# A change to a kernel

A Trainium2 kernel in raw Bass. Each change is traced through the code before it is run; then its result is given, and at the end why.

## The inputs

From the reference program:

~~~python
D_MODEL = 1024
BATCH = 1
SEQ = 512
DEPTH = 1
DEC_BATCH = 8
DEC_SEQ = 4
PAST_LEN = 1024
PAGE_SIZE = 128
D_CONV = D_MODEL // 2
CONV_GROUPS = 8
CONV_W = 3
N_HEADS = 4
HEAD_DK = 64
HEAD_DV = 2 * HEAD_DK
D_ATTN = N_HEADS * HEAD_DV
D_MIX = D_CONV + D_ATTN
D_IN = 3 * D_CONV + 3 * D_ATTN
N_MEM = 256
MEM_HEADS = 4
MEM_DH = D_MODEL // MEM_HEADS
D_FF = 2816
FFN_W = 3
REL_BUCKETS = 32
REL_MAX_EXACT = 16
REL_MAX_DIST = 128
Q_BLOCK = 128
EPS = 1e-6
NEG = -1e30
kernel_name = "hymba_conv_diffattn_decoder_step"
~~~

The reference program's inputs, by name, type and shape:

~~~text
x_prompt: float32 [1, 512, 1024]
x_sample: float32 [8, 4, 1024]
mem_prompt: float32 [1, 256, 1024]
cache_k: float32 [1, 80, 128, 4, 128]
cache_v: float32 [1, 80, 128, 4, 128]
page_table: int32 [8, 8]
state_conv_mix: float32 [1, 8, 2, 512]
state_conv_ffn: float32 [1, 8, 2, 5632]
cache_mem_k: float32 [1, 8, 256, 4, 256]
cache_mem_v: float32 [1, 8, 256, 4, 256]
rel_bias: float32 [32, 4]
norm_mix_w: float32 [1, 1024]
w_in: float32 [1, 1024, 3072]
conv_mix_w: float32 [1, 3, 512]
conv_mix_b: float32 [1, 512]
lambda_q1: float32 [1, 64]
lambda_k1: float32 [1, 64]
lambda_q2: float32 [1, 64]
lambda_k2: float32 [1, 64]
subln_w: float32 [1, 128]
w_out: float32 [1, 1024, 1024]
norm_cross_w: float32 [1, 1024]
norm_mem_w: float32 [1, 1024]
w_cq: float32 [1, 1024, 1024]
w_ckv: float32 [1, 1024, 2048]
w_co: float32 [1, 1024, 1024]
norm_ffn_w: float32 [1, 1024]
w_up: float32 [1, 1024, 5632]
conv_ffn_w: float32 [1, 3, 5632]
conv_ffn_b: float32 [1, 5632]
w_down: float32 [1, 2816, 1024]
norm_final_w: float32 [1024]
~~~

## The kernel

This version passes the check below. Parts that the changes do not touch are left out, as marked.

~~~python
from contextlib import ExitStack
import numpy as np
import concourse.bass as bass
from concourse import mybir
F32 = mybir.dt.float32
F32R = mybir.dt.float32r
I32 = mybir.dt.int32
ALU = mybir.AluOpType
ACT = mybir.ActivationFunctionType
AX = mybir.AxisListType
P = 128
D_MODEL, SEQ, DEC_BATCH, DEC_SEQ, PAST, PAGE = 1024, 512, 8, 4, 1024, 128
D_CONV, HEADS, DK, DV, N_MEM, D_FF, BUCKETS = 512, 4, 64, 128, 256, 2816, 32
MEM_DH = D_MODEL // HEADS
EPS, NEG = 1e-6, -1e30
LAM_INIT = 0.2
KT = D_MODEL // P
CT = D_CONV // P
FT = D_FF // P
HALF_P, HALF_S = SEQ // 2, DEC_BATCH * DEC_SEQ // 2
HALF = HALF_P + HALF_S
TOK = 2 * HALF
BLOCK = [0, P, HALF + HALF_S, HALF + HALF_S + P]
NPAGES = PAST // PAGE
GROUPS, GB = 2, 4
SELF_UNITS = SEQ // P * HEADS
FFN_GROUPS = [range(0, 4), range(4, 8), range(8, 12), range(12, 16), range(16, 22)]
PAIRED = list(range(5, 20, 2))
DIST = 384
W_RING, W_HI_RING = 4, 3
C_PAGE_RING = 8
VEC_ROWS = 5 * KT + 3 * CT + CT + 1
V_MIX, V_CROSS, V_MEM, V_FFN, V_FINAL = 0, KT, 2 * KT, 3 * KT, 4 * KT
V_CW, V_CB, V_SUB = 5 * KT, 5 * KT + 3 * CT, 5 * KT + 4 * CT
def bucket_onehot():
    import math
    m = np.zeros((BUCKETS + 1, DIST), np.float32)
    for col in range(DIST):
        n = col - (P - 1)
        if n < 0:
            m[BUCKETS, col] = 1.0
            continue
        big = 16 + int(np.float32(np.log(np.float32(max(n, 1) / 16.0))) / np.float32(math.log(8.0)) * 16) if n >= 16 else n
        m[min(big, BUCKETS - 1), col] = 1.0
    return m
def row_columns():
    m = np.zeros((P, 5), np.float32)
    for r in range(P):
        if r % 32 < 16:
            m[r, (r % 32) // DEC_SEQ] = 1.0
        else:
            m[r, 4] = 1.0
    return m
OUT_AND_KEYS = [("out", n) for n in range(5)]
OUT_AND_KEYS += [("mem", 0), ("out", 5), ("mem", 1), ("out", 6), ("mem", 2), ("out", 7)]
OUT_AND_KEYS += [("mem", n) for n in range(3, KT)]
LAST_DOWN = f"down{len(FFN_GROUPS) - 1}"
def make_ffn_order():
    order = []
    for g, group in enumerate(FFN_GROUPS):
        for j, i in enumerate(group):
            beside = [(f"down{g - 1}", "add", n) for n in (2 * j, 2 * j + 1)] if g and j < 4 else []
            if i in PAIRED:
                q = PAIRED.index(i)
                order += [("prod", q, r) for r in (1, 2)] + beside[:1] + [("prod", q, r) for r in (5, 6)]
                order += beside[1:] + [("prod", q, r) for r in (7, 3, 4)]
            else:
                order += [("up", "gate", i), ("up", "up", i)] + beside
    return order + [(LAST_DOWN, "add", n) for n in range(KT)]
FFN_ORDER = make_ffn_order()
def make_tiles():
    tiles = []
    def add(phase, kind, i, weight, row0, rows, col):
        tiles.append(dict(phase=phase, kind=kind, i=i, weight=weight, row0=row0, kt=rows // P,
                          col=col, first=all(w["phase"] != phase for w in tiles), n=len(tiles)))
    for h in range(HEADS):
        add("in", "q", h, "w_in", 0, D_MODEL, 3 * D_CONV + h * P)
    for h in range(HEADS):
        add("in", "k", h, "w_in", 0, D_MODEL, 3 * D_CONV + 512 + h * P)
    for h in range(HEADS):
        add("in", "v", h, "w_in", 0, D_MODEL, 3 * D_CONV + 1024 + h * P)
    for c in range(CT):
        for j, kind in ((1, "gc"), (2, "u"), (0, "gb")):
            add("in", kind, c, "w_in", 0, D_MODEL, j * D_CONV + c * P)
    for phase, n in OUT_AND_KEYS:
        add(phase, "add" if phase == "out" else "mem", n, "w_out" if phase == "out" else "w_ckv", 0, D_MODEL, n * P)
    for n in range(KT):
        add("cq", "cq", n, "w_cq", 0, D_MODEL, n * P)
    for n in range(KT, 2 * KT):
        add("mem", "value", n - KT, "w_cv", 0, D_MODEL, 0)
    for n in range(KT):
        add("co", "add", n, "w_co", 0, D_MODEL, n * P)
    for phase, kind, i in FFN_ORDER:
        if phase == "prod":
            continue
        if phase == "up":
            add("up", kind, i, "w_up", 0, D_MODEL, i * P + (D_FF if kind == "up" else 0))
        else:
            group = FFN_GROUPS[int(phase[4:])]
            add(phase, "add", i, "w_down", group[0] * P, len(group) * P, i * P)
    return tiles
TILES = make_tiles()
TILE = {(t["phase"], t["kind"], t["i"]): t["n"] for t in TILES}
FIRST_BY_HALF, AFTER_IN = TILE["in", "gb", 0], TILE["out", "add", 0]
BY_HALF = range(FIRST_BY_HALF, AFTER_IN)
VALUES = range(TILE["mem", "value", 0], TILE["mem", "value", KT - 1] + 1)
FFN_FIRST = TILE[FFN_ORDER[0]]
PRODUCTS = [(q, r) for phase, q, r in FFN_ORDER if phase == "prod"]
BY_ACT, BY_DVE = (1, 5, 6, 4), (2, 7, 3)
ACT_LATER = [i for i in range(len(FFN_GROUPS[0]), FT) if i not in PAIRED and i < FFN_GROUPS[-1][4]]
def make_schedule():
    s = []
    def tile(phase, kind, i):
        s.append(("tile", TILE[phase, kind, i]))
    first, second, third = (TILE["in", "q", h] for h in range(3))
    s += [("apply", "in", 0)] + [("first_split", n, 0, 2) for n in (first, second, third)]
    s += [("part", n, 0) for n in (first, second, third)]
    for k in range(1, KT):
        s.append(("apply", "in", k))
        if k <= 3:
            s.append(("first_split", k - 1, 2, KT))
        s += [("part", n, k) for n in (first, second, third)[:3 if k < 4 else 2]]
    s += [("squares", k, "x") for k in range(KT)] + [("first_split", 3, 0, KT), ("norm", "in")]
    s += [("part", third, k) for k in range(4, KT)]
    tile("in", "q", 0)
    tile("in", "q", 1)
    tile("in", "q", 2)
    s += [("setup_2",), ("bias",)]
    tile("in", "q", 3)
    s += [("near",), ("q_blocks",), ("new_bias",)]
    def keys(g, kq):
        return [("k_score", g, kq, h) for h in range(HEADS)]
    beside = [keys(0, kq) for kq in range(4)]
    beside[3] += [("s_soft", 0), ("s_scale", 0)]
    beside.append([("s_turn", 0)])
    beside += [[("v_out", h - 1), ("s_pv", 0, h - 1)] for h in range(1, HEADS + 1)]
    tiles = [("in", kind, h) for kind in ("k", "v") for h in range(HEADS)] + [("in", "gc", 0)]
    for f, steps in zip(tiles, beside, strict=True):
        tile(*f)
        s.extend(steps)
    s += [("half_tile", TILE["in", "u", 0]), *keys(1, 0), ("s_new", 0), ("s_norm", 0)]
    tile("in", "u", 0)
    s += [("conv", 0, 0), ("conv", 0, 1)]
    units = [(i, h) for i in range(SEQ // P) for h in range(HEADS)]
    behind_scores = {t: [t] for t in range(len(units) + 1)}
    for t, step in ((1, ("conv", 0, 2)), (2, ("mix", 0)), (3, ("mix_lo", 0)), (4, ("s_scale", 1)), (5, ("s_turn", 1)), (6, ("conv", 1, 2)),
                    (8, ("mix", 1)), (8, ("p_lo", 0)), (9, ("mix_lo", 1)),
                    (12, ("conv", 2, 2)), (14, ("mix", 2)), (15, ("mix_lo", 2))):
        behind_scores[t].insert(0, step)
    for t, step in ((10, ("s_out", 0)), (11, ("s_out", 1)), (12, ("p_out", 1)), (15, ("p_out", 2))):
        behind_scores[t].append(step)
    at_end = {1: [("s_rows", 0)] + keys(1, 1), 2: keys(1, 2), 3: keys(1, 3) + [("s_soft", 1)],
              5: [("s_pv", 1, 0), ("conv", 1, 0), ("conv", 1, 1)], 6: [("s_pv", 1, 1)], 7: [("s_pv", 1, 2), ("p_out", 0)],
              8: [("s_pv", 1, 3), ("s_new", 1), ("s_norm", 1)], 9: [("s_rows", 1)],
              10: [("s_lo", 0)], 11: [("s_lo", 1), ("conv", 2, 0), ("conv", 2, 1)], 12: [("p_lo", 1)], 15: [("p_lo", 2)]}
# ... lines 156 to 170 left out
    def split_due():
        while parts_due:
            s.append(("split_hi", parts_due.pop()))
# ... lines 174 to 202 left out
        tile(phase, "add" if phase == "out" else "mem", n)
# ... lines 204 to 222 left out
    behind = [[] for _ in range(12)]
    late = [[] for _ in range(12)]
    scale = {}
    for g in range(GROUPS):
# ... lines 227 to 232 left out
        behind[soft + 1].append(("cs_turn", g))
        late[soft + 1].append(("cs_pv", g, 0))
        behind[soft + 2 + g] += [("cs_pv", g, 1), ("cs_copy", g)]
        late[soft + 2 + g].append(("cs_out", g))
    for j in range(12):
        if j < 8:
            s.append(("c_score", *units[j]))
        if j == 0:
            s.append(("cq_blocks",))
        if j == 8:
            s += behind.pop(8)
            behind.insert(8, [])
        if 1 <= j < 9:
            s.append(("c_turn", *units[j - 1]))
        fill = [("tile", TILE["mem", "value", j])] if j < 8 else [("c_pv", 2 * j - 16)]
        if j == 0:
            s += fill + behind[j]
        else:
            s += behind[j]
            if j < 8:
                s.append(("c_mix", *units[j]))
            if j > 8:
                s.append(("c_pv", 2 * j - 17))
            if j in scale:
                s.append(("cs_scale", scale[j]))
            s += fill + late[j]
            if j in (4, 8):
                s.append(("mv_split", j // 5))
        if j == 0:
            s.append(("c_mix", *units[0]))
    s.append(("c_pv", KT - 1))
    for n in range(KT):
        tile("co", "add", n)
        if n:
            s += [("apply", "up", n - 1), ("squares", n - 1, "x")]
    s += [("apply", "up", KT - 1), ("squares", KT - 1, "x"), ("sum_split", "up")]
    def split_next(n):
        return [("w_hi", n + 2)] if n + 2 < len(TILES) else [], [("w_lo", n + 2)] if n + 2 < len(TILES) else []
    s.append(("pair_load", 0))
    at = 0
    for j, (phase, kind, n) in enumerate(FFN_ORDER):
        if phase == LAST_DOWN:
            break
        if phase == "prod":
            q, r, i = kind, n, PAIRED[kind]
            s.append(("prod", q, r))
            if r == 2:
                s += [("pair_out", q, 1), ("pair_out", q, 2)]
            if r == 6:
                s += [("pair_out", q, 5), ("pair_out", q, 6)]
            if r == 3:
                s += [("pair_out", q, 7), ("pair_out", q, 3), ("up_in", i, 0), ("w_lo", late)]
            if r == 4:
                s += [("taps", i, 0), ("pair_out", q, 4), ("pair_load", q + 1), ("up_in", i, 1), ("taps", i, 1), ("gate", i)]
                s += [("sums", q + 1)] * (i + 2 in PAIRED) + [("act", i)]
            continue
        f = TILE[phase, kind, n]
        hi, lo = split_next(f)
        s.append(("tile", f))
        if phase != "up":
            q = FFN_ORDER[j - 1][1] if FFN_ORDER[j - 1][0] == "prod" else None
            if q is not None and FFN_ORDER[j - 1][2] == 6:
                late = f + 2
                s += hi + [("add", f)]
            else:
                s += hi + lo + [("add", f)]
                if q is not None:
                    s += [("pair_hi", q, 1), ("pair_split", q, 1)]
                if FFN_ORDER[j - 1][0] == "up":
                    i = FFN_ORDER[j - 1][2]
                    if i + 1 in PAIRED:
                        s.append(("pair_split", PAIRED.index(i + 1), 2))
                    s.append(("act", i))
            continue
        i, second = n, kind == "up"
        soon = PAIRED.index(i + 1) if i + 1 in PAIRED else None
        if not second and i == 0:
            s.append(("norm", "up"))
        s += hi + [("up_in", i, int(second))] + lo
        if second and soon is not None:
            s.append(("pair_split", soon, 0))
        if not second and 0 < i <= 4:
            s.append(("blend_lo", i - 1))
        s.append(("taps", i, int(second)))
        if not second and soon is not None:
            s += [("sums", soon)] * (soon == 0) + [("pair_hi", soon, 0), ("pair_hi", soon, 2)]
        if second:
            s.append(("gate", i))
            if i < 4:
                s.append(("blend", i))
            if i < len(FFN_GROUPS[0]) or i not in ACT_LATER:
                s.append(("act", i))
    s += [("half_tile", TILE[LAST_DOWN, "add", n]) for n in range(2)]
    for n in range(KT - 1):
        f = TILE[LAST_DOWN, "add", n]
        hi, lo = split_next(f)
        s += [("tile", f)] + hi + lo + [("add", f)]
        if 0 < n < KT - 1:
            s += [("squares", n - 1, "x"), ("apply", "final", n - 1)]
    s += [("last_half", 0, 0), ("squares", n, "x"), ("apply", "final", n), ("last_half", 0, 1)]
    s += [("last_half", 1, 0), ("final", 0), ("last_half", 1, 1), ("scale", 0), ("final", 1), ("scale", 1)]
    return s
SCHEDULE = make_schedule()
HALVED = {step[1] for step in SCHEDULE if step[0] == "half_tile"}
PARTS = {n: sum(step[:2] == ("part", n) for step in SCHEDULE) for n in range(len(TILES))}
FILLS = {
    "norm": ["S0", "S1"], "bias": ["T0"],
    "v_out": ["T0", "T1"],
    "p_score": ["S0", "S1"], "p_turn": ["T0"],
    "c_score": ["S1"],
    "c_turn": ["T0"],
    "cs_turn": ["S0"],
}
LAST_CUT = (0, HALF, TOK)
Y_PARTS = [(0, 4), (4, 7), (7, KT)]
def number_fills():
    count = dict(S0=0, S1=0, Y0=0, SB=0, T0=0, T1=0)
    out, held = [], {}
    def use(slot):
        count[slot] += 1
        return slot, count[slot] - 1
    for step in SCHEDULE:
        kind = step[0]
        uses = [use(slot) for slot in FILLS.get(kind, [])]
        if kind == "k_score":
            if step[3] == 0:
                held["k"] = use("SB" if step[1] and step[2] else "S0")
            uses = [held["k"]]
        if kind == "s_turn":
            uses = [use(slot) for slot in (("SB", "T0") if step[1] else ("T0", "T1"))]
        if step == ("norm", "in"):
            count["S0"] -= 1
            count["S1"] -= 1
            uses = [use("T0"), use("T1")]
        if kind == "norm" and step[1] == "mem":
            count["S1"] -= 1
# ... lines 369 to 391 left out
        if kind == "cs_pv":
            if step[2] == 0:
                held["cs"] = [use("S0"), use("T1")]
            uses = list(held["cs"])
        if kind == "cs_copy":
            uses = list(held["cs"])
        if kind == "cs_out":
            uses = [*held["cs"], use("T0"), use("T1")]
# ... lines 400 to 404 left out
NUMBERED = number_fills()
PAGE_GROUPS = [(step[1], "k" if step[0] == "k_score" else "v", step[2]) for step in SCHEDULE
               if (step[0] == "k_score" and step[3] == 0) or step[0] == "s_pv"]
PAGE_AREA = [0, 1, 2, 0, 1, 2, 0, 1] + [0, 1] * 4
PAGE_TURN = [PAGE_AREA[:j].count(area) for j, area in enumerate(PAGE_AREA)]
PAGE_LATER = [next((k for k in range(j + 1, len(PAGE_AREA)) if PAGE_AREA[k] == area), None)
              for j, area in enumerate(PAGE_AREA)]
def page_place(n):
    return PAGE_AREA[n // (2 * GB)], n % (2 * GB), PAGE_TURN[n // (2 * GB)]
def self_page(g, cache, kq, b, pg):
    first = PAGE_GROUPS.index((g, cache, kq)) * 2 * GB
    return first + (pg * GB + b if cache == "v" else 2 * b + pg)
def cross_page(g, cache, kt, b):
    return ((g * 2 + (cache == "v")) * 2 + kt) * GB + b
def build(nc, t):
    ctx = ExitStack()
    with ctx:
        sems = {}
        def sem(name):
            if name not in sems:
                sems[name] = ctx.enter_context(nc.semaphore(name))
            return sems[name]
        def sb(name, shape, dtype=F32, stack=ctx, side=None):
            return stack.enter_context(nc.sbuf_tensor(name, shape, dtype, side=side))
        early = ExitStack()
        w_raw = sb("w_raw", [P, W_RING, KT, P], F32, early)
        early.close()
        w_lo = sb("w_lo", [P, W_RING, KT, P], F32R)
        w_hi = sb("w_hi", [P, W_HI_RING, KT, P], F32R)
        x = sb("x", [P, KT, TOK])
# ... lines 435 to 438 left out
        vec = sb("vec", [P, VEC_ROWS])
        fvec = sb("fvec", [P, 8 * FT])
        eps = sb("eps", [P, 1])
        neg_lam = sb("neg_lam", [P, 1])
# ... lines 443 to 457 left out
        def lend(area, start, shape):
            n = int(np.prod(shape))
            v = area[:, start:start + n]
            if len(shape) == 1:
                return v
            names = " ".join(f"d{i}" for i in range(len(shape)))
            return v.rearrange(f"p ({names}) -> p {names}", **{f"d{i}": m for i, m in enumerate(shape)})
        normed = lend(norm_area, 0, (3, TOK))
        square = lend(norm_area, 3 * TOK, (2, TOK))
# ... lines 467 to 534 left out
        CONV = SEQ + 6 * DEC_BATCH
# ... lines 536 to 539 left out
        three = ExitStack()
        f_prefix = sb("f_prefix", [P, 2 * FT, 16], F32, three)
        f_state = sb("f_state", [P, 2 * FT, 18], F32, three)
        up_pad = sb("up_pad", [P, 2, 2, 2 + SEQ + 6 * DEC_BATCH], F32, three)
        conv = sb("conv", [P, 2, 2 + SEQ + 6 * DEC_BATCH], F32, three)
# ... lines 545 to 555 left out
        proj = [ctx.enter_context(nc.psum_tensor(f"proj{i}", [P, 2, 512], F32)) for i in range(2)]
        score = ctx.enter_context(nc.psum_tensor("score", [P, 2, 512], F32))
        bank = {"S0": score[:, 0, :], "S1": score[:, 1, :], "Y0": proj[1][:, 0, :], "SB": proj[1][:, 1, :]}
        THIRD = TILE["in", "q", 2]
        def tile_banks(n):
            return score if n == THIRD else proj[n % 2]
        unit_bank = [proj[0][:, 0, 0:HALF], proj[0][:, 1, 0:HALF], proj[1][:, 0, 0:HALF]]
        for name in ("T0", "T1"):
            bank[name] = ctx.enter_context(nc.psum_tensor(name, [P, 512], F32))[:, :]
# ... lines 565 to 573 left out
        def page(n):
            area, at, _ = page_place(n)
            if area > 0:
                return (pages, more_pages)[area - 1][:, at * HEADS * DV:(at + 1) * HEADS * DV]
            rows = early_pages[at // GB][:, CT:KT, :].rearrange("p a b -> p (a b)")
            return rows[:, at % GB * HEADS * DV:(at % GB + 1) * HEADS * DV]
        def wait_page(eng, n):
            area, at, turn = page_place(n)
            eng.wait_ge(sem(f"slot_landed{area}_{at}"), 16 * (turn + 1))
        def wait_cross_page(eng, n):
            eng.wait_ge(sem(f"slot_landed0_{n % C_PAGE_RING}"), 16 * (PAGE_AREA.count(0) + n // C_PAGE_RING + 1))
        def wait_full(eng, use):
            eng.wait_ge(full[use[0]], use[1] + 1)
        def wait_empty(eng, use):
            if use[1] > 0:
                eng.wait_ge(free[use[0]], use[1])
        def wait_taken(eng, slot, n):
            eng.wait_ge(free[slot], n + 1)
        def wait_tile_out(eng, n):
            if n in VALUES:
                eng.wait_ge(sem("mv_out"), 2 * ((n - VALUES.start) // 4 + 1))
            elif n in BY_HALF:
                eng.wait_ge(part_out, 2 * (n - FIRST_BY_HALF) + 2)
            else:
                gone = sum(len(tiles) for tiles in (BY_HALF, VALUES) if n >= tiles.stop)
                eng.wait_ge(tile_out[n % 2], (n - gone) // 2 + 1)
        def wait_product(eng, q, r):
            eng.wait_ge(part_done, len(BY_HALF) + PRODUCTS.index((q, r)) + 1)
        def wait_pair_out(eng, q, r):
            if r in BY_ACT:
                eng.wait_ge(sem("pair_copied"), len(BY_ACT) * q + BY_ACT.index(r) + 1)
            else:
                eng.wait_ge(part_out, 2 * len(BY_HALF) + len(BY_DVE) * q + BY_DVE.index(r) + 1)
        def wait_pair_lo(eng, q, part):
            eng.wait_ge(sem("pair_lo"), 3 * q + (0, 2, 1).index(part) + 1)
        def wait_up_in(eng, i, j):
            eng.wait_ge(sem("up_in"), 2 * i + 1 + j)
            if i in PAIRED:
                eng.wait_ge(sem("pair_scaled"), 2 * PAIRED.index(i) + j + 1)
            else:
                wait_tile_out(eng, TILE["up", ("gate", "up")[j], i])
        def wait_acts_free(eng, i):
            if i < KT:
                eng.wait_ge(tile_done, TILE["co", "add", KT - 1] + 1)
            else:
                g = next(g for g, group in enumerate(FFN_GROUPS) if i - KT in group)
                eng.wait_ge(tile_done, TILE[f"down{g}", "add", KT - 1] + 1)
        def pair_bank(q, r):
            return "T0" if r == 2 else "T1" if r in (3, 5) else ("S0", "S1")[q % 2]
        def free_dims(ap, start, dims):
            return bass.AP(ap.tensor, ap.offset + start, [list(ap.ap[0])] + [list(d) for d in dims])
        def prompt(ap):
            return free_dims(ap, 0, [(HALF + HALF_S, 2), (1, HALF_P)])
        def samples(ap):
            return ap[:, HALF_P:HALF + HALF_S].rearrange("p (a b q) -> p a b q", a=2, q=DEC_SEQ)
        def prompt_of(banks):
            return free_dims(banks, 0, [(512 + HALF_S, 2), (1, HALF_P)])
        def samples_of(banks):
            return free_dims(banks, HALF_P, [(512 - HALF_P, 2), (DEC_SEQ, GB), (1, DEC_SEQ)])
        def sums_of(u, heads=None):
            area = small[:, 56:64] if u // HEADS % 2 == 0 else small[:, 64:72]
            h = u % HEADS
            return area[:, h:h + 5:4] if heads is None else area[:, 0:heads]
        def halves(ap):
            return ap.rearrange("p (a b) -> p a b", a=2)
        def by_half(ap):
            return ap.rearrange("p (a b) -> p a b", a=2)
        def seqs(ap, lo, hi):
            return ap[:, :, lo:hi].rearrange("p (a b) q -> p a b q", a=2)
        def block_cols(ap, k, i):
            if i < 4:
                return ap[:, k, BLOCK[i]:BLOCK[i] + P]
            return ap[:, k, HALF_P:HALF + HALF_S]
        def head_rows(name, j_step, j0, n):
            return free_dims(bank[name], j0, [(j_step, n), (32, GB), (1, DEC_SEQ)])
        split = {"in": (a_hi, a_lo), "out": (b_hi, b_lo), "mem": (a_hi, a_lo), "cq": (c_hi, c_lo),
                 "co": (a_hi, a_lo), "up": (d_hi, d_lo)}
        for g in range(len(FFN_GROUPS)):
            split[f"down{g}"] = (a_hi, a_lo)
        IN_LAST, OUT_LAST = TILE["in", "gb", CT - 1], TILE["out", "add", KT - 1]
        MEM_FIRST, CQ_LAST, CO_FIRST = TILE["mem", "mem", 0], TILE["cq", "cq", KT - 1], TILE["co", "add", 0]
        norms = [s[1] for s in SCHEDULE if s[0] == "norm"] + ["final"]
        norm_w = {"in": V_MIX, "mem": V_MEM, "cq": V_CROSS, "up": V_FFN, "final": V_FINAL}
        LATE_NORMS = ["mem"]
        use_of = {step: uses for step, uses, _ in NUMBERED}
        latest_at = {step: latest for step, _, latest in NUMBERED}
        attn_parts = {s: n for n, s in enumerate(s for s in SCHEDULE if s[0] in ("s_lo", "p_lo"))}
        LAST = len(TILES) - 1
        block = ctx.enter_context(nc.Block())
        @block.sync
        def _(sp):
            def load_weights(n):
                if n >= len(TILES):
                    return
                w = TILES[n]
                if n >= W_RING:
                    sp.wait_ge(tile_done, n - W_RING + 1)
                if w["kind"] == "value":
                    sp.dma_start(w_raw[:, n % W_RING, :, :], t["w_cv"][w["i"]]).then_inc(w_loaded[n % W_RING], 16)
                    return
                k0 = w["row0"] // P
                sp.dma_start(w_raw[:, n % W_RING, 0:w["kt"], :], t[w["weight"]][w["col"] // P, :, k0:k0 + w["kt"], :]
                             ).then_inc(w_loaded[n % W_RING], 16)
            def load_rows(n, k0, k1, loaded):
                sp.dma_start(w_raw[:, n, k0:k1, :], t["w_in"][TILES[n]["col"] // P, :, k0:k1, :]).then_inc(loaded, 16)
            page_at = {}
            def read_table(g, kq):
                for b in range(GB):
                    for pg in range(2):
                        slot = (4 * g + b) * NPAGES + 2 * kq + pg
                        page_at[g, kq, b, pg] = sp.value_load(page_ids[0:1, slot:slot + 1], min_val=0,
                                                              max_val=t["cache_k"].shape[0] - 1)
# ... lines 686 to 703 left out
            def load_cross(g, cache, kt):
                src = t["cache_mem_k" if cache == "k" else "cache_mem_v"]
                for b in range(GB):
                    n = cross_page(g, cache, kt, b)
                    before = n - C_PAGE_RING
                    if before >= 0:
                        bg, bv, bk = before // 16, before // 8 % 2, before // 4 % 2
                        if not bv:
                            use = use_of["ck_score", bg, bk, 1][0]
                            sp.wait_ge(full[use[0]], use[1] + 1)
# ... lines 714 to 739 left out
            for step, uses, latest in NUMBERED:
                kind, arg = step[0], step[1] if len(step) > 1 else None
                if kind == "tile":
                    load_weights(step[1] + 4)
# ... lines 744 to 759 left out
                if step == ("tile", TILE["in", "q", HEADS - 1]):
                    load_self(*PAGE_GROUPS[2])
                    read_table(0, 3)
                if (kind == "k_score" and step[3] == HEADS - 1) or kind == "s_pv":
                    later = PAGE_LATER[PAGE_GROUPS.index((step[1], "k" if kind == "k_score" else "v", step[2]))]
                    if later is not None:
                        load_self(*PAGE_GROUPS[later])
                        if 4 <= later < 8:
                            read_table(1, later - 4)
                if step == ("s_new", 1):
                    sp.wait_ge(sem("v_pages_read"), 16)
                    sp.dma_start(mem_t, t["mem_prompt"]).then_inc(sem("mem_loaded"), 16)
                if (kind == "ck_score" and step[3] == 0) or kind == "cs_pv":
                    if cross_loads:
                        load_cross(*cross_loads.pop(0))
                if kind == "pair_load" and arg < len(PAIRED):
                    for j, kind_col in enumerate((D_FF, 0)):
                        if arg:
                            wait_product(sp, arg - 1, (2, 3)[j])
                        sp.dma_start(p_raw[:, j, :, :], t["w_up"][(kind_col + PAIRED[arg] * P) // P, :, :, :]
                                     ).then_inc(sem(f"slot_landed1_{j}"), 16)
                if kind == "scale":
                    cols = slice(LAST_CUT[arg], LAST_CUT[arg + 1])
                    for n, (k0, k1) in enumerate(Y_PARTS):
                        sp.wait_ge(sem("y_ready"), 1 + n + len(Y_PARTS) * arg)
                        sp.dma_start(t["out_y"][:, k0:k1, cols], x[:, k0:k1, cols]).then_inc(sem("y_saved"), 16)
        @block.gpsimd
        def _(pool):
# ... lines 788 to 799 left out
            pool.dma_start(row_cols[:, :], t["const_rows"]).then_inc(sem("rows_loaded"), 16)
            for j, name in enumerate(("lambda_q1", "lambda_k1", "lambda_q2", "lambda_k2")):
                ap = t[name]
                pool.dma_start(lams[:, j, :], bass.AP(ap.tensor, ap.offset, [[0, P], [1, DK]])
                               ).then_inc(sem("lams_loaded"), 16)
            def query_rows(h):
                wait_tile_out(pool, TILE["in", "q", h])
                for c in range(2):
                    rows = slice(DK * c, DK * c + DK)
                    lo = 16 * c + 4 * h
                    if h or c:
                        pool.wait_ge(sem("q_rows_ready"), 2 * h + c)
                    pool.tensor_copy(seqs(q_rows[rows, h, :, :], lo, lo + 4), samples(q_t[rows, h, :])
                                     ).then_inc(sem("q_rows_ready"), 1)
# ... lines 814 to 816 left out
            for step, uses, latest in NUMBERED:
                kind, arg = step[0], step[1] if len(step) > 1 else None
                if kind == "bias":
                    sc = t["scratch_bias"]
# ... lines 821 to 835 left out
                if kind == "new_bias":
                    pool.wait_ge(sem("near_ready"), 2)
                    pool.wait_ge(sem("set_up"), 5)
                    for g in range(GROUPS):
                        for b in range(GB):
                            if g or b:
                                pool.wait_ge(sem("new_bias_ready"), GB * g + b)
                            pool.tensor_copy(new_bias[32 * b:32 * b + 32, g, 16 * g + 4 * b:16 * g + 4 * b + 4],
# ... lines 844 to 884 left out
                if kind == "taps":
# ... lines 886 to 891 left out
                    pool.tensor_copy(free_dims(pad, 2 + SEQ, [(6, DEC_BATCH), (1, 2)]),
                                     f_prefix[:, j * FT + i, :].rearrange("p (b w) -> p b w", w=2)
                                     ).then_inc(sem("f_prefix_in"), 1)
                    wait_up_in(pool, i, j)
                    pool.tensor_copy(f_state[:, j * FT + i, :].rearrange("p (b w) -> p b w", w=2),
                                     free_dims(pad, SEQ, [(6, 1 + DEC_BATCH), (1, 2)])
                                     ).then_inc(sem("f_state_ready"), 1)
                    if (i, j) == (FT - 1, 1):
                        pool.wait_ge(sem("f_state_ready"), 2 * FT)
                        pool.dma_start(t["out_conv_ffn"], f_state[:, :, :]).then_inc(sem("f_saved"), 16)
            for name, n in (("k_saved", 16 * HEADS), ("v_saved", 32), ("mix_saved", 16), ("mk_saved", 16),
# ... lines 903 to 905 left out
        def _(pe):
            def values(n):
# ... lines 908 to 911 left out
                for j in range(2):
                    k, cols = 2 * quarter + j, slice(4 * j, 4 * j + 4)
                    w_h, w_l = w_hi[:, n % W_HI_RING, cols, :], w_lo[:, n % W_RING, cols, :]
                    for a, (act, wt) in enumerate(((a_hi, w_h), (a_lo, w_h), (a_hi, w_l))):
                        for rows in range(2):
                            mm = pe.matmul(proj[part][:, rows, :], act[:, k, rows * P:(rows + 1) * P],
# ... lines 918 to 920 left out
            def tile(n, latest, k0, k1):
                w = TILES[n]
                hi, lo = split[w["phase"]]
                if n <= THIRD and k1 <= 2:
                    pe.wait_ge(sem("w_first_lo"), n + 1)
                else:
                    pe.wait_ge(w_lo_ready, n + 1)
                if n == AFTER_IN:
                    wait_tile_out(pe, AFTER_IN - 1)
                elif n == AFTER_IN + 1:
                    pe.wait_ge(part_out, 2 * len(BY_HALF) - 2)
                    wait_taken(pe, "SB", latest["SB"])
                elif n == CO_FIRST + 1:
                    wait_taken(pe, "Y0", latest["Y0"])
                    wait_taken(pe, "SB", latest["SB"])
                elif n >= 2 and n != THIRD:
                    wait_tile_out(pe, n - 2)
                width = HALF if w["phase"] != "mem" else N_MEM
                halves = 2 if w["phase"] != "mem" else 1
                for k in range(k0, k1):
                    if w["first"]:
                        if w["phase"] in ready:
                            pe.wait_ge(ready[w["phase"]], k + 1)
                        elif w["phase"] == "out" and k < CT:
                            pe.wait_ge(sem("mixer_ready"), k + 1)
                        elif w["phase"] == "out" and k == CT:
                            wait_taken(pe, *use_of["p_lo", SEQ // P - 1][0])
                        elif w["phase"] == "co":
                            if k == 0:
                                wait_taken(pe, *use_of["cs_out", GROUPS - 1][2])
                                wait_taken(pe, *use_of["cs_out", GROUPS - 1][3])
                            wait_taken(pe, *use_of["c_pv", k][0])
                        elif w["phase"].startswith("down"):
                            pe.wait_ge(sem("act_ready"), FFN_GROUPS[int(w["phase"][4:])][k] + 1)
                    at = FFN_GROUPS[int(w["phase"][4:])][k] % KT if w["phase"].startswith("down") else k
                    w_h, w_l = w_hi[:, n % W_HI_RING, k, :], w_lo[:, n % W_RING, k, :]
                    for a, (wt, act) in enumerate(((w_h, hi), (w_h, lo), (w_l, hi))):
                        for half in range(halves):
                            mm = pe.matmul(tile_banks(n)[:, half, 0:width], wt,
                                           act[:, at, half * HALF:half * HALF + width], start=(k == 0 and a == 0),
                                           stop=(k == w["kt"] - 1 and a == 2))
                if k1 == w["kt"]:
                    mm.then_inc(tile_done, 1)
            def unit(n, half):
# ... lines 965 to 972 left out
                for k in range(KT):
                    w_h, w_l = w_hi[:, n % W_HI_RING, k, :], w_lo[:, n % W_RING, k, :]
                    pe.matmul(out, w_h, a_hi[:, k, cols], start=(k == 0), stop=False)
                    pe.matmul(out, w_h, a_lo[:, k, cols], start=False, stop=False)
                    mm = pe.matmul(out, w_l, a_hi[:, k, cols], start=False, stop=(k == KT - 1))
                mm.then_inc(tile_done if half else part_done, 1)
            def last_half(half, part):
# ... lines 980 to 986 left out
                for k in range(4) if part == 0 else range(4, kt):
                    w_h, w_l = w_hi[:, LAST % W_HI_RING, k, :], w_lo[:, LAST % W_RING, k, :]
                    at = FFN_GROUPS[-1][k] % KT
                    pe.matmul(out, w_h, hi[:, at, cols], start=(k == 0), stop=False)
# ... lines 991 to 1039 left out
            def turn(use, parts):
                wait_empty(pe, use)
                for src, col in parts:
                    rows = src.shape[0]
                    width = int(np.prod(src.shape[1:]))
                    mm = pe.transpose(bank[use[0]][0:width, col:col + rows], src, ident[0:rows, 0:rows])
                mm.then_inc(full[use[0]], 1)
            for step, uses, latest in NUMBERED:
# ... lines 1048 to 1268 left out
                elif kind == "final":
                    wait_empty(pe, uses[0])
                    wait_pair_out(pe, len(PAIRED) - 1, 4)
                    pe.wait_ge(sem("sums_added"), KT * norms.index("final") + KT - 1)
                    cols = slice(LAST_CUT[arg], LAST_CUT[arg + 1])
# ... lines 1274 to 1278 left out
        def _(act):
            chain = [0]
            squares = [0]
            def done(ins):
                chain[0] += 1
                ins.then_inc(sem("act_step"), 1)
                act.wait_ge(sem("act_step"), chain[0])
            def split_hi(n):
                if n >= len(TILES):
                    return
                kt = TILES[n]["kt"]
                act.wait_ge(w_loaded[n % W_RING], 16 * (n // W_RING + 1))
                if n >= W_HI_RING:
                    act.wait_ge(tile_done, n - W_HI_RING + 1)
                act.activation(w_hi[:, n % W_HI_RING, 0:kt, :], w_raw[:, n % W_RING, 0:kt, :],
                               ACT.Copy).then_inc(w_hi_ready, 1)
            def rstd_of(out, in_, width_scale):
                done(act.activation(out, in_, ACT.Ln, bias=eps[0:out.shape[0], 0:1], scale=width_scale))
                return act.activation(out, out, ACT.Exp, scale=-0.5)
# ... lines 1298 to 1301 left out
            for step, uses, latest in NUMBERED:
# ... lines 1303 to 1317 left out
                elif kind == "squares":
                    q = squares[0]
                    squares[0] += 1
                    if q == KT * norms.index("final"):
                        act.preload_act_table_set("natural_log_exp_and_others")
                        wait_product(act, len(PAIRED) - 1, 4)
                    if q >= 2:
                        act.wait_ge(sem("sums_added"), q - 1)
# ... lines 1326 to 1332 left out
                        wait_tile_out(act, TILE[phase, "add", step[1]])
# ... lines 1334 to 1564 left out
                elif kind == "pair_hi":
# ... lines 1566 to 1572 left out
                    src, dst = (t_raw[:, :, :, :], t_hi[:, :, :, :]) if part == 2 else (p_raw[:, part, :, :], p_hi[:, part, :, :])
                    act.activation(dst, src, ACT.Copy).then_inc(sem("pair_hi"), 1)
                elif kind == "pair_out" and step[2] in BY_ACT:
                    q, r = step[1:]
# ... lines 1577 to 1595 left out
        def _(dve):
            chain = [0]
            squares = [0]
            def done(ins):
                chain[0] += 1
                ins.then_inc(sem("dve_step"), 1)
                dve.wait_ge(sem("dve_step"), chain[0])
            def side(ins):
                chain[0] += 1
                ins.then_inc(sem("dve_step"), 1)
            def settle():
                dve.wait_ge(sem("dve_step"), chain[0])
            def split_lo(n):
                if n >= len(TILES):
                    return
                kt = TILES[n]["kt"]
                dve.wait_ge(w_hi_ready, n + 1)
                dve.tensor_tensor(w_lo[:, n % W_RING, 0:kt, :], w_raw[:, n % W_RING, 0:kt, :],
                                  w_hi[:, n % W_HI_RING, 0:kt, :].bitcast(F32), ALU.subtract).then_inc(w_lo_ready, 1)
            def conv3(pads, outs, cols):
                w = cols[0:3]
                (pp, ps), (op, os) = pads, outs
                side(dve.scalar_tensor_tensor(out=op, in0=by_half(pp[:, 1:1 + SEQ]), scalar=w[1], in1=op,
                                              op0=ALU.mult, op1=ALU.add))
                done(dve.scalar_tensor_tensor(out=os, in0=seqs(ps, 1, 5), scalar=w[1], in1=os,
                                              op0=ALU.mult, op1=ALU.add))
                side(dve.scalar_tensor_tensor(out=op, in0=by_half(pp[:, 2:2 + SEQ]), scalar=w[2], in1=op,
                                              op0=ALU.mult, op1=ALU.add))
                return dve.scalar_tensor_tensor(out=os, in0=seqs(ps, 2, 6), scalar=w[2], in1=os,
                                                op0=ALU.mult, op1=ALU.add)
            for step, uses, latest in NUMBERED:
# ... lines 1627 to 1685 left out
                    def low(k):
                        dve.wait_ge(sem("normed_hi"), KT * m + k + 1)
                        hi, lo = split[arg]
                        dve.tensor_tensor(lo[:, k, cols], normed[:, k % 3, cols], hi[:, k, cols].bitcast(F32),
                                          ALU.subtract).then_inc(ready[arg], 1)
# ... lines 1691 to 1736 left out
                elif kind == "up_in":
# ... lines 1738 to 1753 left out
                    else:
                        n = TILE["up", ("gate", "up")[j], i]
                        dve.wait_ge(tile_done, n + 1)
                        mine, few, taken = prompt_of(proj[n % 2][:, :, :]), samples_of(proj[n % 2][:, :, :]), tile_out[n % 2]
                    dve.tensor_tensor(by_half(pad[:, 2:2 + SEQ]), mine, prompt(rstd), ALU.mult).then_inc(sem("up_in"), 1)
                    dve.tensor_tensor(free_dims(pad, 4 + SEQ, [(6 * GB, 2), (6, GB), (1, DEC_SEQ)]), few, samples(rstd),
                                      ALU.mult).then_inc(taken, 1)
# ... lines 1761 to 1808 left out
                elif kind == "pair_split":
                    q, part = step[1:]
                    dve.wait_ge(sem("pair_hi"), 3 * q + (0, 2, 1).index(part) + 1)
                    dve.wait_ge(sem("sums_made"), q + 1)
                    if part == 2:
# ... lines 1814 to 1910 left out
                elif kind == "s_scale":
                    dve.wait_ge(sem("rows_exp"), arg + 1)
                    done(dve.reciprocal(small[:, 2:3], small[:, 1:2]))
                    done(dve.tensor_tensor(small[:, 3:4], small[:, 2:3], lam_row[:, :], ALU.mult))
                    dve.tensor_scalar(s_sb, s_sb, small[:, 3:4], None, ALU.mult).then_inc(sem("rows_prob"), 1)
                elif kind == "s_turn":
                    for use, rows, a0, n in ((uses[0], P, 0, 8 * GB), (uses[1], 32, 8 * GB, GB)):
# ... lines 1918 to 1943 left out
                elif kind == "p_score":
# ... lines 1945 to 1960 left out
                    else:
                        settle()
                        dve.tensor_scalar(bias, most, -1.0, None, ALU.mult).then_inc(sem("unit_max"), 1)
                elif kind == "p_scale":
                    dve.wait_ge(sem("p_rstd"), arg + 1)
# ... lines 1966 to 2025 left out
                elif kind == "cs_scale":
                    dve.wait_ge(sem("rows_exp"), GROUPS + arg + 1)
                    done(dve.reciprocal(c_small[:, 18:19], c_small[:, 17:18]))
                    dve.tensor_scalar(c_s, c_s, c_small[:, 18:19], None, ALU.mult).then_inc(sem("rows_prob"), 1)
                elif kind == "cs_copy":
                    wait_full(dve, uses[1])
# ... lines 2032 to 2062 left out
_OUTS = [("y", (P, KT, TOK)), ("k", (P, HEADS, TOK)), ("v_prompt", (1, 1, SEQ, HEADS, DV)),
         ("v_sample", (1, DEC_BATCH, DEC_SEQ, HEADS, DV)), ("conv_mix", (P, CT, 18)), ("conv_ffn", (P, 2 * FT, 18)),
         ("mem_k", (P, KT, N_MEM)), ("mem_v", (1, 1, N_MEM, HEADS, MEM_DH))]
def rows(a):
    return np.ascontiguousarray(a.transpose(2, 1, 0)).reshape(a.shape[2], -1)
def returned(got):
    def both(name):
        a = rows(got[name])
        prompt = np.concatenate([a[:HALF_P], a[HALF_P + 2 * HALF_S:]])
        return prompt, np.ascontiguousarray(a[HALF_P:HALF_P + 2 * HALF_S])
    (yp, ys), (kp, ks) = both("y"), both("k")
    mix, ffn = rows(got["conv_mix"]), rows(got["conv_ffn"])
    return (yp.reshape(1, SEQ, D_MODEL), ys.reshape(DEC_BATCH, DEC_SEQ, D_MODEL), kp.reshape(1, 1, SEQ, HEADS, 2 * DK),
            got["v_prompt"], ks.reshape(1, DEC_BATCH, DEC_SEQ, HEADS, 2 * DK), got["v_sample"],
            mix[:2].reshape(1, 1, 2, D_CONV), mix[2:].reshape(1, DEC_BATCH, 2, D_CONV),
            ffn[:2].reshape(1, 1, 2, 2 * D_FF), ffn[2:].reshape(1, DEC_BATCH, 2, 2 * D_FF),
            rows(got["mem_k"]).reshape(1, 1, N_MEM, HEADS, MEM_DH), got["mem_v"])
def columns(*rows):
    return np.concatenate([np.reshape(r, (-1, P)) for r in rows]).T
# ... lines 2082 to 2103 left out
def kernel(**inputs):
# ... lines 2105 to 2112 left out
    for name, a in given.items():
        arrays[f"in_{name}"] = a
        t[name] = nc.dram_tensor(f"in_{name}", a.shape, mybir.dt.from_np(a.dtype), kind="ExternalInput").ap()
    for name, shape in _OUTS:
        t[f"out_{name}"] = nc.dram_tensor(f"out_{name}", shape, F32, kind="ExternalOutput").ap()
    t["scratch_bias"] = nc.dram_tensor("scratch_bias", (HEADS, DIST), F32, kind="Internal").ap()
# ... lines 2119 to 2122 left out
~~~

## The check

Each version is built for the chip and then run in the instruction-level simulator with its race detector on. The run must end, and the outputs must be finite and agree with the reference within bounds. A version can fail by a data race, a semaphore race, a deadlock, NaN or inf, wrong values, a read of memory that it has not written, or a refusal by the build. The simulator fills memory that was never written with NaN and refuses most reads of bytes that still belong to an earlier tile.

## Change 1, to the kernel above

~~~diff
--- before.py
+++ after.py
@@ -25,7 +25,7 @@
 GROUPS, GB = 2, 4
 SELF_UNITS = SEQ // P * HEADS
 FFN_GROUPS = [range(0, 4), range(4, 8), range(8, 12), range(12, 16), range(16, 22)]
-PAIRED = list(range(5, 20, 2))
+PAIRED = list(range(5, 22, 2))
 DIST = 384
 W_RING, W_HI_RING = 4, 3
 C_PAGE_RING = 8
~~~

### Trace

1. The diff has one hunk. `PAIRED` goes from 5, 7, ..., 19 (8 entries) to 5, 7, ..., 21 (9 entries). This changes `FFN_ORDER`, `TILES`, `PRODUCTS`, `ACT_LATER` and the schedule. It touches semaphores `pair_hi`, `pair_lo`, `sums_made`, `pair_scaled`, `w_lo_ready`, buffers `p_raw`, `p_hi`, `t_raw`, `t_hi`, `w_lo`, and banks S0, S1, T0, T1.

2. `make_ffn_order`, first pair: group `range(4, 8)`, i=5, j=1, so `beside` holds down0 tiles 2 and 3. The order is products 1, 2, tile 2, products 5, 6, tile 3, products 7, 3, 4. Middle pair, i=13: j=1 in group 3, also two tiles. Old last pair, i=19: g=4, j=3, `beside` holds down3 tiles 6 and 7. New pair, i=21: j=5, and the condition `if g and j < 4` gives an empty list. Its order is products 1, 2, 5, 6, 7, 3, 4 with no tile between them. Its predecessor i=20 has j=4 and no beside tile either.

3. Do the tile numbers stay sound? `up` tiles for i=21 disappear, two entries, so parity of the following tiles is kept. The last up tiles are gate 20 and up 20. Their `split_next` yields `w_hi` and `w_lo` for f+2, namely down4 tiles 0 and 1. `wait_up_in` takes its `PAIRED` branch for 21 and does not look up a missing tile. This closes for the printed users of `TILE`.

4. Does the raw weight of pair q=8 arrive? Product 4 of q=7 emits `("pair_load", q + 1)`, which is 8 and passes `arg < len(PAIRED)`. The following `pair_load` 9 is rejected by the same test on the sync queue. `("sums", q + 1)` is emitted at i=19 because 21 is in `PAIRED`, so the sums step for q=8 exists. Part 0 and the sums have a producer.

5. Which splits are scheduled for q=8? At gate tile 20, `soon` is 8, and `("pair_hi", soon, 0), ("pair_hi", soon, 2)` are appended. At up tile 20, `("pair_split", soon, 0)` is appended. The remaining splits have other sources:
 - `("pair_split", PAIRED.index(i + 1), 2)` sits under `if phase != "up"` and `if FFN_ORDER[j - 1][0] == "up"`. It needs a down tile right after the up tile.
 - `("pair_hi", q, 1), ("pair_split", q, 1)` sit in the same branch and need a down tile right after product 2.

6. For q=0, i=4 is followed by down0 tile 0, which emits `pair_split 0, 2`, and the tile after product 2 emits part 1. For q=7, i=18 has j=2, followed by down3 tile 4, and down3 tile 6 follows product 2. Both get three splits. For q=8, up 20 is followed by product 1 and product 2 by product 5, so neither branch runs. Missing are `pair_split 8 2`, `pair_hi 8 1` and `pair_split 8 1`.

7. Semaphore values: `wait_pair_lo` asks for `3 * q + (0, 2, 1).index(part) + 1`. For q=8 that is 25 for part 0, 26 for part 2 and 27 for part 1. The splits scheduled are 3·8+1 = 25 in all. A wait for 26 or 27 can never be met. The body of `product` is left out, so which product waits for which part is not shown. The helper's numbering covers parts 2 and 1, and `pair_load` ties reuse of both `p_raw` halves to products, so all parts serve products.

8. What follows the stall? The tensor queue stops within the q=8 products. The vector engine then waits in `pair_out` for a product, through a full bank or `part_done`, and `final` waits for pair 8, product 4. No printed line supplies the missing increments from elsewhere.

9. A second fault: at r == 3 the schedule appends `("w_lo", late)`. For q=8 no tile follows product 6, so `late` remains from q=7: down3 tile 7 plus 2, which is up tile 20. Its `split_lo` would run again and `w_lo_ready` be raised once too often, making later `w_lo_ready` waits one tile early. This stands after `pair_out` 7 and 3 in vector order, so it lies behind products that probably never complete.

10. Could a bank or order conflict come before? `pair_bank(8, r)` gives S0, T0, T1, as for even q. `number_fills` is partly left out, so bank counts for the added products cannot be checked here. Acts stay in order: 20 is not in `ACT_LATER` (i < 20 fails), so `act 20` precedes `act 21`.

11. Ranking: the missing parts of pair 8 are met first and hold on every schedule; the extra `w_lo` lies behind them. The forecast is a hang, with the tensor engine waiting for `pair_lo` at 26 or 27 while it stops at 25.

Verdict before the run: it deadlocks (chance of passing: 2 in 100).

### Result

The version deadlocked.

~~~text
DeadlockException: Deadlock detected!
simulate(): machine quiescent with 5 timeline(s) still parked — deadlock:
  Core 0: PE is stuck at I-8691 (EventSemaphore, just before kernel.py:1036): pair_lo (Sem204) is 25 and must be >= 26. Everything found on this core that adds to it has run; DVE I-12692 (TensorTensor, kernel.py:1817) is the last in program order.
  Core 0: PL is stuck at I-1814 (EventSemaphore, just before kernel.py:896): up_in (Sem189) is 42 and must be >= 43. DVE I-12717 (TensorTensor, kernel.py:1758) would add 1, but comes 5 instructions after I-12709, where DVE is stuck; 1 more instruction would add to it.
  Core 0: SP is stuck at I-1474 (DMACopy, kernel.py:675): tile_done (Sem106) is 122 and must be >= 123. PE I-8834 (Matmult, kernel.py:959) would add 1, but comes 130 instructions after I-8691, where PE is stuck; 7 more instructions would add to it.
  Core 0: ACT is stuck at I-10581 (EventSemaphore, just before kernel.py:1581): part_done (Sem109) is 68 and must be >= 69. PE I-8703 (Matmult, kernel.py:1038) would add 1, but comes 12 instructions after I-8691, where PE is stuck; 4 more instructions would add to it.
  Core 0: DVE is stuck at I-12709 (EventSemaphore, just before kernel.py:1823): part_done (Sem109) is 68 and must be >= 71. PE I-8703 (Matmult, kernel.py:1038) would add 1, but comes 12 instructions after I-8691, where PE is stuck; 4 more instructions would add to it.
~~~

## Trying a fix

Steps 5 to 7 found it: PE waits for `pair_lo` at 26 and it holds 25. A repair must supply parts 2 and 1 of pair 8 where no tile follows, in the helper's order, and drop the repeated `w_lo` of step 9.

~~~diff
--- before.py
+++ after.py
@@ -279,8 +279,12 @@
             if r == 2:
                 s += [("pair_out", q, 1), ("pair_out", q, 2)]
+                if FFN_ORDER[j + 1][0] == "prod":
+                    s += [("pair_hi", q, 1), ("pair_split", q, 1)]
             if r == 6:
                 s += [("pair_out", q, 5), ("pair_out", q, 6)]
             if r == 3:
-                s += [("pair_out", q, 7), ("pair_out", q, 3), ("up_in", i, 0), ("w_lo", late)]
+                s += [("pair_out", q, 7), ("pair_out", q, 3), ("up_in", i, 0)]
+                if FFN_ORDER[j - 2][0] != "prod":
+                    s.append(("w_lo", late))
             if r == 4:
                 s += [("taps", i, 0), ("pair_out", q, 4), ("pair_load", q + 1), ("up_in", i, 1), ("taps", i, 1), ("gate", i)]
@@ -319,4 +323,6 @@
         if second:
             s.append(("gate", i))
+            if soon is not None and FFN_ORDER[j + 1][0] == "prod":
+                s.append(("pair_split", soon, 2))
             if i < 4:
                 s.append(("blend", i))
~~~

Pair 8 now gets its splits in the order 0, 2, 1, so `pair_lo` reaches 27, and the conditions leave pairs 0 to 7 as they were. No weight tile is split twice. The remaining risk is in left-out bodies: product 6 or 7 may rely on the `add` steps that used to stand between products, and the last norm now follows a pair more closely. Both likely have waits counted by pair, so a pass is the likelier end. Chance of passing: 77 in 100.

The patched version passed the check.

The pass confirms that pair 8 gets its parts 2 and 1 through two of the three added conditions; the third only drops the repeated `w_lo`. `PAIRED` still ends at 21. The patch cures the fault and gives up no part of the change. The dropped `w_lo` was not tried alone, so the run does not prove that hunk necessary; the patched version was not run on a chip. The forecast's remark on left-out bodies was a guess and marked as likely.

## Why change 1 failed

The rule is that of a counted wait: every part that `wait_pair_lo` numbers for a pair needs its own scheduled `pair_split`. The two branches that schedule parts 2 and 1 also depend on a down tile standing in the right place. In the kernel before the change the last pair was 19, with `j` = 3, so down tiles stood beside it and beside 18, and both branches ran.

A chip would hang too (not run): the waits come from the code, and the Trainium skill's page on debugging hangs lists unsatisfiable waits as a cause.

The trace in hindsight. The forecast was right. Steps 5 to 7 decided it. One statement is false: step 1 lists `ACT_LATER` among the things that change. Its test `i < FFN_GROUPS[-1][4]` stops at 19, so 21 was never in it and the list stays 4, 6, ..., 18. The slip did not touch the forecast. Step 7 inferred from `pair_load` that every part serves a product, while the body of `product` is left out. The result settles part of the open point: `part_done` at 68 is 10 tiles of `BY_HALF` plus 56 products plus 2, so products 1 and 2 of pair 8 complete, and product 5 waits for 26. The second fault, in step 9, was never reached, since DVE stops while waiting for product 7. The patched version does not have it, because `if FFN_ORDER[j - 2][0] != "prod":` drops the stale call. Step 10 left the bank counts open, and the patched version, also with 9 pairs, met no such fault in the simulator.

To carry over. When a list of software-pipelined items is extended, check for each new item that every schedule branch emitting its preparation steps still runs, and compare the semaphore's final count with the highest value its waits ask for.
